# Modulated transformer block: feed-forward, bidirectional delta-rule mixer, feed-forward, final norm

A Trainium2 kernel in Tile, and a series of changes to it. Each change is traced through the code, then its result is given.

The kernel loads a 1024 by 512 activation `h` into SBUF and runs a feed-forward, a mixer with two-way scans over four chunks, a second feed-forward and a final norm. Each norm of `h` squares the rows on ScalarE, sums them by VectorE adds and by matmuls against `ones` in `rstd_bcast`, and spreads the reciprocal root back through PSUM; `ada` and `modulation` supply the shifts, scales and gates. Weights and activations are split into a high and a low float32r part, and three matmuls per tile accumulate into PSUM banks of the pools `psum`, `psum_ch` and `psx`. In the start loop eight banks gather the first eight feed-forward tiles while the modulated input is still being made. The waits come from the tiles: a reader waits for the writer, and a new tile waits until the earlier holder of its slot, or of its closed pool's space, has been used for the last time.

## The inputs

The reference program's inputs, by name, type and shape:

~~~text
x: float32 [1, 512, 1024]
c: float32 [1, 1024]
w_ada: float32 [1, 1024, 9216]
b_ada: float32 [1, 9216]
norm_ffn1: float32 [1, 1024]
w_ffn1_up: float32 [1, 1024, 5632]
w_ffn1_down: float32 [1, 2816, 1024]
norm_mix: float32 [1, 1024]
w_in: float32 [1, 1024, 7712]
conv_a: float32 [1, 3, 512]
conv_dn: float32 [1, 5, 3072]
a_log_fwd: float32 [1, 8]
dt_bias_fwd: float32 [1, 8]
a_log_bwd: float32 [1, 8]
dt_bias_bwd: float32 [1, 8]
dn_norm: float32 [1, 128]
w_a_out: float32 [1, 512, 1024]
w_b_out: float32 [1, 1024, 1024]
w_out: float32 [1, 1024, 1024]
norm_ffn2: float32 [1, 1024]
w_ffn2_up: float32 [1, 1024, 5632]
w_ffn2_down: float32 [1, 2816, 1024]
norm_final: float32 [1024]
~~~

## The kernel

This version passes the check below. Parts that the changes do not touch are left out, as marked.

~~~python
from contextlib import ExitStack
import concourse.bass as bass
import concourse.tile as tile
from concourse import mybir
from concourse._compat import with_exitstack
F32 = mybir.dt.float32
F32R = mybir.dt.float32r
I32 = mybir.dt.int32
ACT = mybir.ActivationFunctionType
ALU = mybir.AluOpType
AX = mybir.AxisListType
PSUM = bass.MemoryType.PSUM
DRAM = bass.MemoryType.DRAM
P = 128
T = 512
D = 1024
KT = D // P
FF = 2816
FT = FF // P
NC = T // P
H = 8
EPS = 1e-6
WOFF = 600
SL, NL, RAW, ZB, CP, FLB = 5, 5, 3, 1, 6, 2
RAW0, WF0 = 5, 3
E8 = 8
HP = 300
ACC, TP, CH = 3, 1, 2
A1, M1 = 50, 18
GROUPS = ((0, 1, 2), (3, 4, 5), (6, 7))
WT = 2
EMIT = """
b0*10 z b1*3 b2 b1*4 b2*2 z b1*2 b4 b2*2 b3*2 p1 b3*3 b2 b3 p1 b2 i0 z p1 b4*2 s1 b4 b2 b3 b4 b3 b1
b4 b3 b4*2 p0 z p1 b4 s1*2 p2 s0 s1*2 z p1 p0 s1 b4 i1 s1 p2 s0 p2 s1 s2 b2 b6 z b6 p2 s0 s2 p0 b5 z
b6*2 p2 b5 g b6 z b7 b6 s0 b6 b7 p5 b6 p4 b3 b6 g*2 p4 s2 s0 p3 s2 p0 p4 b2 p5 g p3 p4 p5 s3 b5 s2 g
# ... lines 36 to 39 left out
EMIT = [t for x in EMIT for t in [x.split("*")[0]] * int((x + "*1").split("*")[1])]
# ... lines 41 to 64 left out
):
    nc = tc.nc
    pe, act, dve, pool = nc.tensor, nc.scalar, nc.vector, nc.gpsimd
    def open_pool(stack, name, bufs=1, **kw):
        if "space" not in kw:
            kw["reuse_waits"] = "tile"
        return stack.enter_context(tc.tile_pool(name=name, bufs=bufs, **kw))
# ... lines 72 to 74 left out
    upool = open_pool(ctx, "upool")
    sm = {}
    lead = {}
    psum = open_pool(ctx, "psum", bufs=ACC, space=PSUM)
    psx = open_pool(ctx, "psx", bufs=1, space=PSUM)
    psum_ch = open_pool(ctx, "psum_ch", bufs=CH, space=PSUM)
    def bank(tag="acc", pool_=None):
        return (pool_ or psum).tile([P, 512], F32, tag=tag, name=tag, **({"bufs": TP} if tag == "tp" else {}))
    def idle_work(n):
        ps = bank()
        for i in range(n):
            pe.matmul(ps[:, 0:P], ident[:], ones[:], start=True, stop=True)
    ones = const.tile([P, P], F32, name="ones")
    pool.memset(ones[:], 1.0)
    ident = const.tile([P, P], F32, name="ident")
    pool.affine_select(out=ident[:], in_=ones[:], pattern=[[-1, P]], compare_op=ALU.is_equal,
                       fill=0.0, base=0, channel_multiplier=1)
    mhalf = const.tile([P, 32], F32, name="mhalf")
    pool.memset(mhalf[:], -0.5)
    first = ExitStack()
    start = ExitStack()
    start.enter_context(tc.high_priority(1000))
    sm["p"] = open_pool(first, "small", bufs=2, side="right")
    h = open_pool(first, "big", side="right").tile([P, KT, T], F32, tag="big", name="h")
    sp0 = open_pool(start, "start")
    crow = sp0.tile([1, 2, T], F32, name="crow")
    tw = sp0.tile([P, 1], F32, name="tw")
    nc.scalar.dma_start(crow[:].rearrange("p a b -> p (a b)"), cT)
    for k in range(0, KT, 2):
        nc.sync.dma_start(h[:, k : k + 2, :], xT[:, k : k + 2, :])
    b_sb = const.tile([P, 72], F32, name="b_sb")
    nc.scalar.dma_start(b_sb[:], b_ada)
    nw = const.tile([P, 4, KT], F32, name="nw")
    nc.scalar.dma_start(nw[:], norms)
    act.activation(out=tw[:], in_=mhalf[:, 0:1], func=ACT.Silu)
    ssum = [sm["p"].tile([P, T], F32, tag="ssum", bufs=1, name="ssum"), None]
    for k in range(KT):
        if k == 0:
            act.activation(out=ssum[0][:], in_=h[:, k, :], func=ACT.Square)
            continue
        sq = sp0.tile([P, T], F32, tag="sq0", bufs=4, name="sq0")
        act.activation(out=sq[:], in_=h[:, k, :], func=ACT.Square)
        if k == KT - 1:
            ssum[1] = sq
        else:
            dve.tensor_add(ssum[0][:], ssum[0][:], sq[:])
    cs = sm["p"].tile([P, D], F32, tag="cs", bufs=1, name="cs")
    for i in range(2):
        ps = bank("o", psx) if i else bank("ch", psum_ch)
        pe.matmul(ps[:], ones[0:1, :], crow[:, i, :], start=True, stop=True)
        act.activation(out=cs[:, T * i : T * i + T], in_=ps[:], func=ACT.Silu)
    idle_work(14)
    part = const.tile([P, 72], F32, name="part")
    mod = const.tile([P, 72], F32, name="mod")
    ga = const.tile([P, 3, KT], F32, name="ga")
    def ada(n, sp=None):
        raw = (sp or wraw).tile([P, D], F32, tag="raw", name="raw")
        nc.sync.dma_start(raw[:], w_ada[n])
        dve.scalar_tensor_tensor(out=raw[:], in0=raw[:], scalar=1.0, in1=cs[:], op0=ALU.mult, op1=ALU.mult,
                                 accum_out=part[:, n : n + 1])
    def modulation(a, b, step=1):
        dve.tensor_add(mod[:, a:b:step], part[:, a:b:step], b_sb[:, a:b:step])
    def mod_scale(i, a=0, b=KT):
        dve.scalar_tensor_tensor(out=ga[:, i, a:b], in0=mod[:, 24 * i + 8 + a : 24 * i + 8 + b], scalar=1.0,
                                 in1=nw[:, i, a:b], op0=ALU.add, op1=ALU.mult)
    def mod_gate(i):
        dve.tensor_scalar(out=mod[:, 24 * i + 16 : 24 * i + 24], in0=mod[:, 24 * i + 16 : 24 * i + 24],
                          scalar1=0.5, scalar2=None, op0=ALU.mult)
    def weight(src, nk, sp=None):
        sp = sp or wsp
        with tc.high_priority(WOFF):
            raw = wraw.tile([P, nk, P], F32, tag="raw", name="raw")
            nc.sync.dma_start(raw[:], src)
            parts = []
            for k in range(0, nk, 4):
                n = min(4, nk - k)
                hi = sp.tile([P, n, P], F32R, tag="hi", name="hi")
                act.copy(hi[:], raw[:, k : k + n, :])
                lo = sp.tile([P, n, P], F32R, tag="lo", name="lo")
                dve.tensor_sub(lo[:], raw[:, k : k + n, :], hi[:].bitcast(F32))
                parts.append((hi, lo))
        return parts
    def product_steps(ps, w, rhs, k0, nk, first, last, t0=0, t1=T):
        rh, rl = rhs
        for k in range(nk):
            a, b = first and k == 0, last and k == nk - 1
            wh, wl = (x[:, k % 4, :] for x in w[k // 4])
            pe.matmul(ps[:, t0:t1], wh, rh[:, k0 + k, t0:t1], start=a, stop=False)
            pe.matmul(ps[:, t0:t1], wl, rh[:, k0 + k, t0:t1], start=False, stop=False)
            pe.matmul(ps[:, t0:t1], wh, rl[:, k0 + k, t0:t1], start=False, stop=b)
            yield
    def product(*args):
        for _ in product_steps(*args):
            pass
    def split(hi, lo, src):
        act.copy(hi, src)
        dve.tensor_sub(lo, src, hi.bitcast(F32))
    def square_in(sums, hk, k, t0=0, t1=T):
        if k == 0:
            act.activation(out=sums[0][:, t0:t1], in_=hk, func=ACT.Square)
            return
        sq = sm["p"].tile([P, t1 - t0], F32, tag="sq", name="sq")
        act.activation(out=sq[:], in_=hk, func=ACT.Square)
        if k == KT - 1:
            sums[1] = sq
        else:
            dve.tensor_add(sums[0][:, t0:t1], sums[0][:, t0:t1], sq[:])
    def new_sums():
        return [sm["p"].tile([P, T], F32, tag="ssum", bufs=1, name="ssum"), None]
    def rstd_bcast(sums, t0, t1, tag, keep=0):
        n = (t1 - t0) // P
        ps = bank("tp", psx)
        for i in range(n):
            pe.matmul(ps[:, i : i + 1], sums[0][:, t0 + i * P : t0 + (i + 1) * P], ones[:, 0:1], start=True,
                      stop=len(sums) == 1)
            if len(sums) == 2:
                pe.matmul(ps[:, i : i + 1], sums[1][:, i * P : (i + 1) * P], ones[:, 0:1], start=False, stop=True)
        if keep:
            idle_work(keep)
        ms = sm["p"].tile([P, NC], F32, tag="ms", name="ms")
        dve.tensor_scalar(out=ms[:, 0:n], in0=ps[:, 0:n], scalar1=1.0 / D, scalar2=EPS, op0=ALU.mult,
                          op1=ALU.add)
        rs = sm["p"].tile([P, NC], F32, tag="rs", name="rs")
        pool.tensor_tensor(out=rs[:, 0:n], in0=ms[:, 0:n], in1=mhalf[:, 0:n], op=ALU.pow)
        bc = bank(tag, psx)
        for i in range(n):
            pe.matmul(bc[:, i * P : i * P + P], rs[:, i : i + 1].to_broadcast([P, P]), ident[:], start=True, stop=True)
        return bc
    def new_u():
        return (upool.tile([P, KT, T], F32R, tag="uh", name="uh"), upool.tile([P, KT, T], F32R, tag="ul", name="ul"))
    def modulated(u, h, i, t0, t1, bc):
        uh, ul = u
        for k in range(KT):
            t = sm["p"].tile([P, t1 - t0], F32, tag="t", name="t")
            sh = mod[:, 24 * i + k : 24 * i + k + 1]
            dve.scalar_tensor_tensor(out=t[:], in0=h[:, k, t0:t1], scalar=ga[:, i, k : k + 1],
                                     in1=bc[:, 0 : t1 - t0], op0=ALU.mult, op1=ALU.mult)
            act.activation(out=uh[:, k, t0:t1], in_=t[:], func=ACT.Identity, bias=sh)
            dve.scalar_tensor_tensor(out=ul[:, k, t0:t1], in0=t[:], scalar=sh,
                                     in1=uh[:, k, t0:t1].bitcast(F32), op0=ALU.add, op1=ALU.subtract)
    HALVES = ((0, T // 2, "kq"), (T // 2, T, "o"))
    def residual(ws, rhs, gate, h, res, ssum, after, hp=0, tail=1, hook=None):
        def close(m, ps, r, t0, t1):
            dve.scalar_tensor_tensor(out=h[:, m, t0:t1], in0=ps[:, t0:t1], scalar=gate[:, m : m + 1],
                                     in1=r[:, t0:t1], op0=ALU.mult, op1=ALU.add)
            square_in(ssum, h[:, m, t0:t1], m, t0, t1)
        for m in range(KT - tail):
            ps, r = bank(), res(m)
            for i, (w, k0, nk, first, last) in enumerate(ws(m)):
                product(ps, weight(w, nk), rhs, k0, nk, first, last)
                if hook:
# ... lines 226 to 228 left out
        for m in range(KT - tail, KT):
            ww = [(weight(w, nk, lead["p"]), k0, nk, f, l) for w, k0, nk, f, l in ws(m)]
            held.append((m, ww, [bank()] * 2 if tail > 1 else [bank(), bank()], res(m)))
        def half(i):
            for m, ww, ps, r in held:
                for w, k0, nk, f, l in ww:
                    yield from product_steps(ps[i], w, rhs, k0, nk, f, l, *HALVES[i][:2])
        todo = [half(0), half(1)]
        for i, (t0, t1, tag) in enumerate(HALVES):
            for _ in todo[i]:
                pass
            with tc.high_priority(hp * i):
                for m, ww, ps, r in held:
                    close(m, ps[i], r, t0, t1)
                bc = rstd_bcast(ssum, t0, t1, tag)
            after(t0, t1, bc)
    def ffn(st, u, h, wu, wd, gate0, ssum, after, early=None, hook=None, hook2=None, hp=0, base=0):
        gp = open_pool(st, "gp")
        tp = open_pool(st, "ftp", bufs=2)
        gh = gp.tile([P, FT, T], F32R, name="gh")
        gl = gp.tile([P, FT, T], F32R, name="gl")
        if early is None:
            base = 4
            early = [bank() if m < 3 else bank("ch", psum_ch) for m in range(4)]
            ws = [weight(wu[m], KT, lead["p"]) for m in range(4)]
            for t0, t1, tag in HALVES:
                for w, ps in zip(ws, early):
                    product(ps, w, u, 0, KT, True, True, t0, t1)
        ne = len(early)
        for j in range(FT):
            ps = []
            for s in range(2):
                i = 2 * j + s - ne
                if i < 0:
                    ps.append(early[i])
                    continue
                ps.append(bank())
                product(ps[-1], weight(wu[i + base], KT), u, 0, KT, True, True)
                if hook:
                    hook(i)
            sa = tp.tile([P, T], F32, tag="sa", name="sa")
# ... lines 270 to 272 left out
        residual(lambda m: [(wd[m, :, k0 : k0 + nk, :], k0, nk, k0 == 0, k0 == 16) for k0, nk in ((0, 8), (8, 8), (16, 6))],
                 (gh, gl), mod[:, gate0 : gate0 + KT], h, lambda m: h[:, m, :], ssum, after, hp, hook=hook2)
    def mixer(st, u, h, post):
        uh, ul = u
# ... lines 277 to 279 left out
        hsave = scr.tile([P, KT, T], F32, tag="hsave", name="hsave")
        nc.scalar.dma_start(hsave[:], h[:])
        ybd = scr.tile([P, H, T], F32, tag="ybd", name="ybd")
        pad = scr.tile([P, KT, T], F32, tag="pad", name="pad")
        yad = scr.tile([P, 4, T], F32, tag="yad", name="yad")
        zd = scr.tile([P, H, T], F32, tag="zd", name="zd")
        gtd = scr.tile([P, 16, T], F32, tag="gtd", name="gtd")
        early, made, yb, away = {}, set(), [], []
        def project(i):
            made.add(i)
            if i in early:
                return early[i]
            ps = bank()
            product(ps, weight(w_in[i], KT), u, 0, KT, True, True)
            return ps
        dn = ExitStack()
# ... lines 296 to 298 left out
        with ExitStack() as dd:
            beta = dnc.tile([P, NC, 16], F32, name="beta")
            G = dnc.tile([P, 2, NC, H], F32, name="G")
            eG = dnc.tile([P, 2, NC, H], F32, name="eG")
            dt = open_pool(dd, "dt")
            tri = dt.tile([P, 2, P], F32, name="tri")
            pool.affine_select(out=tri[:, 0, :], in_=ones[:], pattern=[[1, P]], compare_op=ALU.is_ge,
                               fill=0.0, base=0, channel_multiplier=-1)
            pool.affine_select(out=tri[:, 1, :], in_=ones[:], pattern=[[-1, P]], compare_op=ALU.is_ge,
                               fill=0.0, base=0, channel_multiplier=1)
            raw = dt.tile([P, KT, 32], F32, tag="bar", name="bar")
            nc.sync.dma_start(raw[:], w_ba)
            bw = dt.tile([P, KT, 64], F32R, name="bw")
            split(bw[:, :, 0:32], bw[:, :, 32:64], raw[:])
            sel = dt.tile([64, 32], F32, name="sel")
            dve.tensor_add(sel[:], ident[0:64, 0:32], ident[0:64, 32:64])
            lp = open_pool(dd, "mlead", bufs=6)
            ew = {i: weight(w_in[i], KT, lp) for i in (12, 20, 28)}
            ps = bank("ch", psum_ch)
            def early_half(t0, t1):
                for i, w in ew.items():
                    if t0 == 0:
                        early[i] = bank()
                    product(early[i], w, u, 0, KT, True, True, t0, t1)
            for t0, t1 in ((0, T // 2), (T // 2, T)):
                for k in range(KT):
                    pe.matmul(ps[0:64, t0:t1], bw[:, k, :], uh[:, k, t0:t1], start=k == 0, stop=False)
                    pe.matmul(ps[0:64, t0:t1], bw[:, k, :], ul[:, k, t0:t1], start=False, stop=k == KT - 1)
                if t0 == 0:
                    early_half(t0, t1)
            bat = dt.tile([64, T], F32, tag="bat", name="bat")
            act.copy(bat[:], ps[0:64, :])
            ps = bank("tp", psx)
            for c in range(NC):
                pe.matmul(ps[:, 32 * c : 32 * c + 32], bat[:, P * c : P * c + P], sel[:], start=True, stop=True)
            tb = ps[:, 0 : 32 * NC].rearrange("p (c x) -> p c x", c=NC)
            act.activation(out=beta[:], in_=tb[:, :, 0:16], func=ACT.Sigmoid)
            x = dt.tile([P, NC, 16], F32, tag="spx", name="spx")
            dve.tensor_tensor(out=x[:], in0=tb[:, :, 16:32],
                              in1=hp_sb[:, 1, :].unsqueeze(1).to_broadcast([P, NC, 16]), op=ALU.add)
            nea = dt.tile([P, 16], F32, tag="nea", name="nea")
            act.activation(out=nea[:], in_=hp_sb[:, 0, :], func=ACT.Exp)
            e = dt.tile([P, NC, 16], F32, tag="spe", name="spe")
            act.activation(out=e[:], in_=x[:], func=ACT.Abs)
            act.activation(out=e[:], in_=e[:], func=ACT.Exp, scale=-1.0)
            s = dt.tile([P, NC, 16], F32, tag="sps", name="sps")
            dve.tensor_scalar(out=s[:], in0=e[:], scalar1=2.0, scalar2=None, op0=ALU.add)
            dve.reciprocal(s[:], s[:])
            dve.tensor_mul(s[:], s[:], e[:])
            s2 = dt.tile([P, NC, 16], F32, tag="sp2", name="sp2")
            dve.tensor_mul(s2[:], s[:], s[:])
            dve.tensor_scalar(out=e[:], in0=s2[:], scalar1=1.0 / 17, scalar2=None, op0=ALU.mult)
            for n in (15, 13, 11, 9, 7, 5, 3):
                dve.scalar_tensor_tensor(out=e[:], in0=e[:], scalar=1.0 / n, in1=s2[:], op0=ALU.add,
                                         op1=ALU.mult)
            dve.scalar_tensor_tensor(out=e[:], in0=e[:], scalar=1.0, in1=s[:], op0=ALU.add, op1=ALU.mult)
            dve.tensor_scalar(out=x[:], in0=x[:], scalar1=0.0, scalar2=None, op0=ALU.max)
            dve.scalar_tensor_tensor(out=x[:], in0=e[:], scalar=2.0, in1=x[:], op0=ALU.mult, op1=ALU.add)
            g = dt.tile([P, 2, NC, H], F32, tag="g", name="g")
            for d in range(2):
                dve.scalar_tensor_tensor(
                    out=g[:, d], in0=x[:, :, d * H : d * H + H], scalar=-1.0,
                    in1=nea[:, d * H : d * H + H].unsqueeze(1).to_broadcast([P, NC, H]),
                    op0=ALU.mult, op1=ALU.mult)
            ps = bank("tp", psx)
            for d in range(2):
                pe.matmul(ps[:, 32 * d : 32 * d + 32], tri[:, d, :], g[:, d].rearrange("p c h -> p (c h)"),
# ... lines 366 to 370 left out
            gt = dt.tile([64, P], F32, tag="gt", name="gt")
            act.copy(gt[:], ps[0:64, 0:P])
            grow = scr.tile([H, 2, NC * P], F32, tag="grow", name="grow")
            nc.sync.dma_start(grow[:].rearrange("h d (c p) -> (d c) h p", p=P), gt[:])
            early_half(T // 2, T)
        with dn:
            slot = open_pool(dn, "slot", bufs=SL)
            t64 = [[one.tile([P, 8, 64], F32, name=f"t64_{i}{z}") for z in range(2)] for i in range(2)]
# ... lines 379 to 381 left out
            def taps(acc, src, w, n):
                mid = n // 2
                act.activation(out=acc[:], in_=src[:], func=ACT.Copy, scale=w[:, mid : mid + 1])
                for i in range(n):
                    o = i - mid
                    lo, hi = max(0, -o), T - max(0, o)
                    if o:
                        dve.scalar_tensor_tensor(out=acc[:, lo:hi], in0=src[:, lo + o : hi + o],
                                                 scalar=w[:, i : i + 1], in1=acc[:, lo:hi], op0=ALU.mult,
                                                 op1=ALU.add)
            def short_conv(i):
                ps = project(12 + i)
                acc = cp.tile([P, T], F32, tag="cacc", name="cacc")
                taps(acc, ps, cvd_sb[:, i], 5)
                return acc
            def build(hd, s):
# ... lines 398 to 400 left out
                E = [wk.tile([P, NC, P], F32, tag="E", bufs=4, name=x) for x in ("ef", "eb")]
# ... lines 402 to 407 left out
                qT = s["qT"] = slot.tile([P, T], F32, tag="qT", name="qT")
                act.activation(out=qT[:], in_=cq[:], func=ACT.Silu)
                kT = s["kT"] = slot.tile([P, T], F32, tag="kT", name="kT")
# ... lines 411 to 414 left out
                ss = slot.tile([P, 2, NC], F32, tag="ss", name="ss")
                junk = one.tile([P, P], F32, tag="junk", name="junk")
                def tok(src, dst, sq, tag="tp"):
                    ps = bank(tag, psx)
                    for c in range(NC):
                        pe.transpose(ps[:, c * P : c * P + P], src[:, c * P : c * P + P], ident[:])
                    if dst is not None:
                        act.copy(dst[:].rearrange("p c x -> p (c x)"), ps[:])
                    if sq is not None:
                        for c in range(NC):
                            act.activation(out=junk[:], in_=ps[:, c * P : c * P + P] if dst is None else dst[:, c, :],
                                           func=ACT.Square, accum_out=ss[:, sq, c : c + 1])
                kt = s["kt"] = slot.tile([P, NC, P], F32, tag="kt", name="kt")
                tok(kT, kt, 0)
                vt = s["vt"] = slot.tile([P, NC, P], F32, tag="vt", name="vt")
# ... lines 430 to 432 left out
                st_ = s["st"] = slot.tile([P, 8, 8], F32, tag="st", name="st")
# ... lines 434 to 470 left out
                nl = s["nl"] = slot.tile([P, 2, NC, P], F32, tag="nl", bufs=NL, name="nl")
                at = s["at"] = slot.tile([P, 2, NC, P], F32, tag="at", name="at")
# ... lines 473 to 493 left out
            def invert(heads):
                nb = 32 * len(heads)
                dl = scr.tile([4, P, 8, P], F32, tag="dl", name="dl")
                for i, s in enumerate(heads):
                    nc.sync.dma_start(dl[i], s["nl"][:].rearrange("p d c x -> p (d c) x"))
                A = one.tile([nb, 32, 32], F32, tag="A", name="A")
# ... lines 500 to 507 left out
                for j in range(1, 31):
                    n = 31 - j
                    tmp = one.tile([nb, 240], F32, tag="tmp", name="tmp")
# ... lines 511 to 515 left out
                da = scr.tile([P, 32, 32], F32, tag="da", name="da")
                nc.sync.dma_start(da[0:nb], A[:])
                return da
            def place(i, s, da, j):
                th, tht = t64[i]
                for b in range(4):
                    lo = 32 * j + 8 * b
                    co = 32 * (b % 2)
                    nc.sync.dma_start(th[32 * b : 32 * b + 32, :, co : co + 32],
                                      da[lo : lo + 8].rearrange("n r x -> r n x"))
                return merge(s, t64[i])
            def merge(s, tt):
# ... lines 528 to 533 left out
                w = one.tile([P, 8, 32], F32, tag="w", bufs=2, name="w")
# ... lines 535 to 561 left out
                w2 = one.tile([64, 8, 64], F32, tag="w2", bufs=2, name="w2")
# ... lines 563 to 574 left out
                def sc(x, lo):
                    return x[lo : lo + 64].unsqueeze(2).to_broadcast([64, NC, 64])
# ... lines 577 to 588 left out
            def scan(hd, s):
                kT, kt, vt, qT, at, f = (s[n] for n in ("kT", "kt", "vt", "qT", "at", "f"))
                ys, Ss = [{}, {}], [{}, {}]
                for step in range(NC):
                    for d in range(2):
                        c = step if d == 0 else NC - 1 - step
                        n = d * NC + c
                        S = Ss[d].get(c)
                        r = vt[:, c, :]
                        if S is not None:
                            ps = bank("ch", chp)
                            pe.matmul(ps[:, 0:P], kT[:, c * P : c * P + P], S[:], start=True, stop=True)
                            rt = wk.tile([P, P], F32, tag="r", bufs=4, name="r")
# ... lines 602 to 606 left out
                        y = ys[d][c] = wk.tile([P, P], F32, tag="y", bufs=16, name="y")
# ... lines 608 to 611 left out
                        if step < NC - 1:
                            yw = wk.tile([P, P], F32, tag="yw", bufs=4, name="yw")
# ... lines 614 to 617 left out
                            Sn = Ss[d][c + (1 if d == 0 else -1)] = wk.tile([P, P], F32, tag="S", bufs=12, name="S")
# ... lines 619 to 624 left out
                on = wk.tile([P, NC, P], F32, tag="on", bufs=1, name="on")
# ... lines 626 to 630 left out
                for d in range(2):
                    pq = bank("ch", chp)
                    for c in Ss[d]:
                        pe.matmul(pq[:, c * P : c * P + P], qT[:, c * P : c * P + P], Ss[d][c][:], start=True,
                                  stop=True)
                    for c in Ss[d]:
                        dve.scalar_tensor_tensor(out=on[:, c, :], in0=pq[:, c * P : c * P + P],
                                                 scalar=eG[:, d, c, hd : hd + 1], in1=on[:, c, :],
                                                 op0=ALU.mult, op1=ALU.add)
                yield
                rr = wk.tile([P, 2, NC], F32, tag="rr", name="rr")
                junk = one.tile([P, P], F32, tag="junk", name="junk")
# ... lines 643 to 645 left out
                dve.scalar_tensor_tensor(out=rr[:, 0], in0=rr[:, 0], scalar=1.0 / P, in1=rr[:, 1], op0=ALU.mult,
                                         op1=ALU.add)
                pool.tensor_tensor(out=rr[:, 1], in0=rr[:, 0], in1=mhalf[:, 0:NC], op=ALU.pow)
                for c in range(NC):
                    dve.tensor_scalar(out=on[:, c, :], in0=on[:, c, :], scalar1=rr[:, 1, c : c + 1],
                                      scalar2=None, op0=ALU.mult)
                yield
                ps = bank("tp", psx)
                for c in range(NC):
                    pe.transpose(ps[:, c * P : c * P + P], on[:, c, :], ident[:])
                while "z" not in s:
                    next(fill["z"])
                z = wk.tile([P, T], F32, tag="z", bufs=ZB, name="z")
                nc.scalar.dma_start(z[:], zd[:, hd, :])
                dve.scalar_tensor_tensor(out=z[:], in0=ps[:], scalar=dn_w[:, 0:1], in1=z[:],
                                         op0=ALU.mult, op1=ALU.mult)
                if len(made) < 60:
                    nc.scalar.dma_start(ybd[:, hd, :], z[:])
                    away.append(hd)
                else:
                    if not yb:
                        yb.extend(new_u())
                    split(yb[0][:, hd, :], yb[1][:, hd, :], z[:])
            chp = psum_ch
            S = [{} for _ in range(H)]
            def zgate(hd):
                pz = project(36 + hd)
                z = cp.tile([P, T], F32, tag="fl", bufs=FLB, name="zg")
                act.activation(out=z[:], in_=pz[:], func=ACT.Silu)
                nc.scalar.dma_start(zd[:, hd, :], z[:])
                S[hd]["z"] = True
                yield
            def branch_a(i):
                pv, pc = project(8 + i), project(4 + i)
                t = cp.tile([P, T], F32, tag="cacc", name="prea")
                acc = cp.tile([P, T], F32, tag="fl", bufs=FLB, name="acca")
                act.copy(acc[:], pv[:])
                dve.tensor_mul(t[:], pc[:], acc[:])
                yield
                taps(acc, t, cva_sb[:, i], 3)
                pb = project(i)
                dve.tensor_mul(acc[:], pb[:], acc[:])
                nc.scalar.dma_start(yad[:, i, :], acc[:])
                yield
            def gate(i):
                pg = project(44 + i)
                acc = cp.tile([P, T], F32, tag="fl", bufs=FLB, name="gacc")
                act.copy(acc[:], pg[:])
                nc.scalar.dma_start(gtd[:, i, :], acc[:])
                yield
            def branch_a_out():
                names = ("qT", "kT", "kt", "vt")
                yah = [slot.tile([P, T], F32R, tag=names[i], name="yah") for i in range(4)]
                yal = [slot.tile([P, T], F32R, tag=names[i], name="yal") for i in range(4)]
                for i in range(4):
                    ya = cp.tile([P, T], F32, tag="fl", bufs=FLB, name="ya")
                    nc.scalar.dma_start(ya[:], yad[:, i, :])
                    split(yah[i][:], yal[i][:], ya[:])
                for m in range(KT):
                    pa = bank()
                    (wh, wl), = weight(w_ao[m], 4)
                    for k in range(4):
                        pe.matmul(pa[:], wh[:, k, :], yah[k][:], start=k == 0, stop=False)
                        pe.matmul(pa[:], wl[:, k, :], yah[k][:], start=False, stop=False)
                        pe.matmul(pa[:], wh[:, k, :], yal[k][:], start=False, stop=k == 3)
                    acc = cp.tile([P, T], F32, tag="fl", bufs=FLB, name="pacc")
                    act.copy(acc[:], pa[:])
                    nc.scalar.dma_start(pad[:, m, :], acc[:])
                    yield
            def branch_b():
                while away:
                    i = away.pop(0)
                    t = cp.tile([P, T], F32, tag="cacc", name="yb")
                    nc.scalar.dma_start(t[:], ybd[:, i, :])
                    if not yb:
                        yb.extend(new_u())
                    split(yb[0][:, i, :], yb[1][:, i, :], t[:])
                    yield
            def chained(gens):
                for g in gens:
                    yield from g
# ... lines 727 to 729 left out
            def done(t):
                return t in live and live[t] is None
            def advance(t):
                kind, i = t[0], int(t[1:] or 0)
                if kind == "y" and (len(made) < 60 or not away):
                    return
                if kind in fill:
# ... lines 737 to 744 left out
                if t not in live:
                    g = i if kind == "i" else [i in x for x in GROUPS].index(True)
                    before = {"b": [], "i": [f"b{x}" for x in GROUPS[g]], "p": [f"p{i - 2}"] * (i > 1) + [f"i{g}"],
                              "s": [f"s{i - 2}"] * (i > 1) + [f"p{i}"]}[kind]
# ... lines 749 to 761 left out
        with ExitStack() as mg:
            sm["p"] = open_pool(post, "small2", bufs=2, side="right")
            h2 = open_pool(post, "big2", side="right").tile([P, KT, T], F32, name="h2")
            ssum = new_sums()
            lead2 = open_pool(post, "lead2", bufs=6, side="right")
            mw = open_pool(mg, "mw", bufs=2)
            mp = open_pool(mg, "mp")
            ybh, ybl = yb
            mh = mp.tile([P, KT, T], F32R, name="mh")
            ml = mp.tile([P, KT, T], F32R, name="ml")
            for m in range(KT):
                sa = mw.tile([P, T], F32, tag="sa", name="msa")
                nc.scalar.dma_start(sa[:], gtd[:, m, :])
                act.activation(out=sa[:], in_=sa[:], func=ACT.Sigmoid)
                pa = mw.tile([P, T], F32, tag="pa", name="mpa")
                nc.scalar.dma_start(pa[:], pad[:, m, :])
                dve.tensor_mul(sa[:], sa[:], pa[:])
                sb = mw.tile([P, T], F32, tag="sb", name="msb")
                nc.scalar.dma_start(sb[:], gtd[:, KT + m, :])
                act.activation(out=sb[:], in_=sb[:], func=ACT.Sigmoid)
                pb = bank()
                product(pb, weight(w_bo[m], KT), (ybh, ybl), 0, KT, True, True)
                dve.tensor_mul(sb[:], sb[:], pb[:])
                dve.tensor_add(sa[:], sa[:], sb[:])
                split(mh[:, m, :], ml[:, m, :], sa[:])
            def saved(m):
                hm = mw.tile([P, T], F32, tag="hm", bufs=4, name="hm")
                nc.scalar.dma_start(hm[:], hsave[:, m, :])
                return hm
            lead["p"] = open_pool(mg, "wlead", bufs=2 * WT)
            u2 = new_u()
            residual(lambda m: [(w_o[m], 0, KT, True, True)], (mh, ml), mod[:, 40:48], h2, saved, ssum,
                     lambda *t: modulated(u2, h2, 2, *t), tail=WT)
            lead["p"] = lead2
        return u2, h2, ssum
    lead["p"] = open_pool(first, "lead", bufs=6, side="right")
    u = new_u()
    bc = rstd_bcast(ssum, 0, T, "kq", 9)
    idle_work(6)
    bs = sp0.tile([P, T], F32, name="bs")
    act.copy(bs[:], bc[:])
    sp1 = open_pool(start, "start_raw", bufs=RAW0)
    b1 = sp0.tile([P, KT], F32, name="b1")
    dve.tensor_scalar(out=b1[:], in0=b_sb[:, KT : 2 * KT], scalar1=1.0, scalar2=None, op0=ALU.add)
    def scale_shift(k):
        ada(KT + k, sp1)
        dve.scalar_tensor_tensor(out=ga[:, 0, k : k + 1], in0=part[:, KT + k : KT + k + 1], scalar=b1[:, k : k + 1],
                                 in1=nw[:, 0, k : k + 1], op0=ALU.add, op1=ALU.mult)
        ada(k, sp1)
        modulation(k, k + 1)
    scale_shift(0)
    for k in range(KT):
        if k + 1 < KT:
            scale_shift(k + 1)
        raw = sp1.tile([P, E8, P], F32, tag="wf", bufs=WF0, name="wf")
        nc.sync.dma_start(raw[:], w1f[k])
        wh = sp1.tile([P, E8, P], F32R, tag="wfh", bufs=2, name="wfh")
        act.copy(wh[:], raw[:])
        sh = mod[:, k : k + 1]
        t = sp0.tile([P, T], F32, tag="t", bufs=2, name="t")
        dve.scalar_tensor_tensor(out=t[:], in0=h[:, k, :], scalar=ga[:, 0, k : k + 1], in1=bs[:] if k else bc[:],
                                 op0=ALU.mult, op1=ALU.mult)
        uh, ul = u[0][:, k, :], u[1][:, k, :]
        act.activation(out=uh, in_=t[:], func=ACT.Identity, bias=sh)
        dve.scalar_tensor_tensor(out=ul, in0=t[:], scalar=sh, in1=uh.bitcast(F32), op0=ALU.add, op1=ALU.subtract)
        wl = sp1.tile([P, E8, P], F32R, tag="wfl", bufs=2, name="wfl")
        dve.tensor_sub(wl[:], raw[:], wh[:].bitcast(F32))
        if k == 0:
            early = [bank() for _ in range(ACC)] + [bank("ch", psum_ch) for _ in range(CH)]
            early += [bank(x, psx) for x in ("o", "kq", "tp")]
        terms = ((wh, uh), (wh, ul), (wl, uh))
        steps = [(m, i) for i in range(3) for m in range(E8)] if k == 0 else [(m, i) for m in range(E8) for i in range(3)]
        for m, i in steps:
            pe.matmul(early[m][:], terms[i][0][:, m, :], terms[i][1], start=k == 0 and i == 0,
                      stop=k == KT - 1 and i == 2)
    dn_w = const.tile([P, 1], F32, name="dn_w")
    nc.scalar.dma_start(dn_w[:], dnn)
    cva_sb = const.tile([P, 4, 3], F32, name="cva_sb")
    nc.scalar.dma_start(cva_sb[:], cva)
    cvd_sb = const.tile([P, 24, 5], F32, name="cvd_sb")
    nc.scalar.dma_start(cvd_sb[:], cvd)
    hp_sb = const.tile([P, 2, 16], F32, name="hp_sb")
    nc.scalar.dma_start(hp_sb[:], hp.unsqueeze(0).to_broadcast([P, 2, 16]))
    start.close()
    csd = open_pool(ctx, "csd", space=DRAM).tile([P, D], F32, name="csd")
    def spread(a, b, j0, j1, then):
        def hook(j):
            if j0 <= j < j1:
                for n in range(a + (b - a) * (j - j0) // (j1 - j0), a + (b - a) * (j + 1 - j0) // (j1 - j0)):
                    ada(n)
                    if n == 23:
                        modulation(16, 24)
                        mod_gate(0)
                if j == j1 - 1:
                    then()
        return hook
    def mixer_ready():
        modulation(24, 64)
        nc.sync.dma_start(csd[:], cs[:])
        mod_scale(1)
        mod_scale(2)
    def last_ready():
        modulation(64, 72)
        mod_gate(2)
    u1 = u
    with ExitStack() as st:
        u2 = new_u()
        ffn(st, u1, h, w1u, w1d, 16, ssum, lambda *t: modulated(u2, h, 1, *t), early,
            spread(16, A1, 0, 2 * FT - E8, lambda: None), spread(A1, 64, 0, M1, mixer_ready))
    first.close()
    with ExitStack() as st:
        u, h, ssum = mixer(st, u2, h, ctx)
    def final(t0, t1, bc):
        for k in range(KT):
            dve.scalar_tensor_tensor(out=h[:, k, t0:t1], in0=h[:, k, t0:t1], scalar=nw[:, 3, k : k + 1],
                                     in1=bc[:, 0 : t1 - t0], op0=ALU.mult, op1=ALU.mult)
            if k % 2:
                (nc.sync, nc.scalar)[k // 2 % 2].dma_start(out[:, k - 1 : k + 1, t0:t1], h[:, k - 1 : k + 1, t0:t1])
    with ExitStack() as st:
        cs = open_pool(st, "cs2").tile([P, D], F32, name="cs2")
        nc.scalar.dma_start(cs[:], csd[:])
        ffn(st, u, h, w2u, w2d, 64, ssum, final, hook=spread(64, 72, 8, 2 * FT - 8, last_ready), hp=HP)
def _layout(i):
    import numpy as np
    def a(name):
        return np.asarray(i[name])
    def cols(v):
        return v.reshape(-1, P).T
    def tiles(w):
        k, n = w.shape
        return w.reshape(k // P, P, n // P, P).transpose(2, 1, 0, 3)
    def up(w):
        t = tiles(w)
        return np.stack([t[:FT], t[FT:]], axis=1).reshape(2 * FT, P, KT, P)
# ... lines 896 to 924 left out
def kernel(**inputs):
# ... lines 926 to 928 left out
    arrays = _layout(inputs)
    nc = bacc.Bacc("TRN2", target_bir_lowering=False, num_devices=1)
    aps = [
        nc.dram_tensor(k, v.shape, mybir.dt.from_np(v.dtype), kind="ExternalInput").ap()
        for k, v in arrays.items()
    ]
    out = nc.dram_tensor("out", (P, KT, T), F32, kind="ExternalOutput").ap()
# ... lines 936 to 941 left out
~~~

## The check

Each version is built for the chip and then run in the instruction-level simulator with its race detector on. The run must end, and the outputs must be finite and agree with the reference within bounds. A version can fail by a data race (a PSUM bank conflict among them), a semaphore race, a deadlock, NaN or inf, wrong values, a read of memory that it has not written, or a refusal by the build. The simulator fills memory that was never written with NaN and refuses most reads of bytes that still belong to an earlier tile. Tile gives a tile its slot at its first write; tiles of one tag take their slots in the order in which the code first writes them, while other ready work may be reordered; a deadlock over slots is found when the kernel is built.

## Change 1, to the kernel above

~~~diff
--- before.py
+++ after.py
@@ -801,18 +801,10 @@
     bs = sp0.tile([P, T], F32, name="bs")
     act.copy(bs[:], bc[:])
     sp1 = open_pool(start, "start_raw", bufs=RAW0)
-    b1 = sp0.tile([P, KT], F32, name="b1")
-    dve.tensor_scalar(out=b1[:], in0=b_sb[:, KT : 2 * KT], scalar1=1.0, scalar2=None, op0=ALU.add)
-    def scale_shift(k):
-        ada(KT + k, sp1)
-        dve.scalar_tensor_tensor(out=ga[:, 0, k : k + 1], in0=part[:, KT + k : KT + k + 1], scalar=b1[:, k : k + 1],
-                                 in1=nw[:, 0, k : k + 1], op0=ALU.add, op1=ALU.mult)
-        ada(k, sp1)
-        modulation(k, k + 1)
-    scale_shift(0)
+    early = [bank() for _ in range(ACC)] + [bank("ch", psum_ch) for _ in range(CH)] + [bank(x, psx) for x in ("o", "kq", "tp")]
     for k in range(KT):
-        if k + 1 < KT:
-            scale_shift(k + 1)
+        for n in (8 + k, k):
+            ada(n, sp1)
         raw = sp1.tile([P, E8, P], F32, tag="wf", bufs=WF0, name="wf")
         nc.sync.dma_start(raw[:], w1f[k])
         wh = sp1.tile([P, E8, P], F32R, tag="wfh", bufs=2, name="wfh")
~~~

The change drops `b1` and `scale_shift`, calls `ada(8 + k)` and `ada(k)` directly in each round of the start loop, and adds a list of `early` banks ahead of that loop. Two things are to be checked: whether the `early` banks requested before the loop and again at `k == 0` fit the PSUM slots, and whether `ga[:, 0, k]` and `mod[:, k]` are written before the loop reads them.

The list ahead of the loop names 3 tiles of `acc`, 2 of `ch` and one each of `o`, `kq` and `tp`. A tile takes its slot at its first write, and no line writes those eight: at `k == 0` the name `early` is bound to eight new tiles before `pe.matmul(early[m][:]` runs. The new eight meet 3, 2, 1, 1 and 1 slots, so every bank can be had.

`ada` writes `raw` and `part[:, n : n + 1]` and nothing else. Row 0 of `ga` had its writer inside `scale_shift`, which is gone. The other writer is `mod_scale`, called only as `mod_scale(1)` and `mod_scale(2)` in `mixer_ready`, for rows 1 and 2. Round 0 computes `t` with `scalar=ga[:, 0, k : k + 1]`, a column of `ga` that nothing has written.

`mod[:, k : k + 1]` has lost its `modulation` call too. It is read as `bias=sh` by the activation that takes `t` as input, so the read of `ga` comes first.

Verdict: it reads memory that it has not written, or goes out of bounds.

Result: the version read memory that it had not written, or went out of bounds.

~~~text
RuntimeError: Attempt to read data for sbuf tensor ga_150 (id: 25) accessed memory that's uninitialized
~~~

## Change 2, to the kernel above

~~~diff
--- before.py
+++ after.py
@@ -107,15 +107,15 @@
     nw = const.tile([P, 4, KT], F32, name="nw")
     nc.scalar.dma_start(nw[:], norms)
     act.activation(out=tw[:], in_=mhalf[:, 0:1], func=ACT.Silu)
-    ssum = [sm["p"].tile([P, T], F32, tag="ssum", bufs=1, name="ssum"), None]
+    ssum = [sm["p"].tile([P, T], F32, tag="ssum", bufs=1, name="ssum")]
     for k in range(KT):
         if k == 0:
             act.activation(out=ssum[0][:], in_=h[:, k, :], func=ACT.Square)
             continue
         sq = sp0.tile([P, T], F32, tag="sq0", bufs=4, name="sq0")
         act.activation(out=sq[:], in_=h[:, k, :], func=ACT.Square)
-        if k == KT - 1:
-            ssum[1] = sq
+        if k >= KT - 2:
+            ssum.append(sq)
         else:
             dve.tensor_add(ssum[0][:], ssum[0][:], sq[:])
     cs = sm["p"].tile([P, D], F32, tag="cs", bufs=1, name="cs")
@@ -184,11 +184,10 @@
     def rstd_bcast(sums, t0, t1, tag, keep=0):
         n = (t1 - t0) // P
         ps = bank("tp", psx)
-        for i in range(n):
-            pe.matmul(ps[:, i : i + 1], sums[0][:, t0 + i * P : t0 + (i + 1) * P], ones[:, 0:1], start=True,
-                      stop=len(sums) == 1)
-            if len(sums) == 2:
-                pe.matmul(ps[:, i : i + 1], sums[1][:, i * P : (i + 1) * P], ones[:, 0:1], start=False, stop=True)
+        for j, sq in enumerate(sums):
+            for i in range(n):
+                o = i * P if j else t0 + i * P
+                pe.matmul(ps[:, i : i + 1], sq[:, o : o + P], ones[:, 0:1], start=j == 0, stop=j == len(sums) - 1)
         if keep:
             idle_work(keep)
         ms = sm["p"].tile([P, NC], F32, tag="ms", name="ms")
@@ -817,6 +816,8 @@
         nc.sync.dma_start(raw[:], w1f[k])
         wh = sp1.tile([P, E8, P], F32R, tag="wfh", bufs=2, name="wfh")
         act.copy(wh[:], raw[:])
+        modulation(k, k + 9, 8)
+        mod_scale(0, k, k + 1)
         sh = mod[:, k : k + 1]
         t = sp0.tile([P, T], F32, tag="t", bufs=2, name="t")
         dve.scalar_tensor_tensor(out=t[:], in0=h[:, k, :], scalar=ga[:, 0, k : k + 1], in1=bs[:] if k else bc[:],
~~~

The change keeps the last two squares as separate entries of `ssum`, makes `rstd_bcast` loop over sums outside and columns inside, and recomputes `mod` and `ga` in the start loop. Two things are to be checked: whether each column of `ps` in `rstd_bcast` ends as the total of all entries of `sums`, and whether the repeated `modulation` and `mod_scale` leave `mod` and `ga` at the right values.

In `rstd_bcast`, entry 0 starts columns 0 to 3 with `start=True`. The Trainium skill's page on PSUM says such a matmul clears the written-bits of the whole bank, so only column 3 keeps its bit. Entry 1 overwrites columns 0 to 2, losing `sums[0]`. That is a fault met only when the kernel runs. `modulation(k, k + 9, 8)` and `mod_scale` write `mod` columns `k` and `k + 8` and `ga[:, 0, k]` from finished `part`, so `mod` and `ga` are right.

`ssum` now has three entries and goes on to `ffn`. There `square_in` replaces `sums[1]`; `sums[2]` stays the last `sq0` tile of `sp0`, so `residual`'s `rstd_bcast` reads it after `start.close()`. Until then its space is held.

`gp` opens next on that side, and `gh`, 22 × 512 × 4 = 45,056 bytes, covers `sp0`. With `reuse_waits` set, `gh` waits for that read, which follows products over `gh`. Two rounds fill both `sa` slots, the third waits, the 3 `acc` banks fill unread, then `hi` and `raw` stall: a deadlock.

Verdict: it deadlocks.

Result: the version deadlocked.

~~~text
DeadlockException: Deadlock detected!
Tile sa_594 (needed by I-595, InstActivation from kernel.py::269) is waiting for a slot of tag 'sa' (without tag= or offset=, a tile's tag is its name) of pool 'ftp' (bufs=2); all of that tag's slots are held by sa_584, sa_589.
Tile acc_720 (needed by I-731, InstMatmult from kernel.py::162) is waiting for a slot of tag 'acc' (without tag= or offset=, a tile's tag is its name) of pool 'psum' (bufs=3); all of that tag's slots are held by acc_604, acc_639, acc_682.
Tile hi_770 (needed by I-771, InstTensorCopy from kernel.py::152) is waiting for a slot of tag 'hi' (without tag= or offset=, a tile's tag is its name) of pool 'wsp' (bufs=3); all of that tag's slots are held by hi_723, hi_727, hi_766.
[cut]
~~~

## Change 3, to the kernel above

~~~diff
--- before.py
+++ after.py
@@ -797,26 +797,20 @@
     lead["p"] = open_pool(first, "lead", bufs=6, side="right")
     u = new_u()
     bc = rstd_bcast(ssum, 0, T, "kq", 9)
-    idle_work(6)
+    idle_work(8)
     bs = sp0.tile([P, T], F32, name="bs")
     act.copy(bs[:], bc[:])
     sp1 = open_pool(start, "start_raw", bufs=RAW0)
-    b1 = sp0.tile([P, KT], F32, name="b1")
-    dve.tensor_scalar(out=b1[:], in0=b_sb[:, KT : 2 * KT], scalar1=1.0, scalar2=None, op0=ALU.add)
-    def scale_shift(k):
-        ada(KT + k, sp1)
-        dve.scalar_tensor_tensor(out=ga[:, 0, k : k + 1], in0=part[:, KT + k : KT + k + 1], scalar=b1[:, k : k + 1],
-                                 in1=nw[:, 0, k : k + 1], op0=ALU.add, op1=ALU.mult)
-        ada(k, sp1)
-        modulation(k, k + 1)
-    scale_shift(0)
+    early = [bank() for _ in range(ACC)] + [bank("ch", psum_ch) for _ in range(CH)] + [bank(x, psx) for x in ("o", "kq", "tp")]
     for k in range(KT):
-        if k + 1 < KT:
-            scale_shift(k + 1)
+        for n in (8 + k, k):
+            ada(n, sp1)
         raw = sp1.tile([P, E8, P], F32, tag="wf", bufs=WF0, name="wf")
         nc.sync.dma_start(raw[:], w1f[k])
         wh = sp1.tile([P, E8, P], F32R, tag="wfh", bufs=2, name="wfh")
         act.copy(wh[:], raw[:])
+        modulation(k, k + 9, 8)
+        mod_scale(0, k, k + 1)
         sh = mod[:, k : k + 1]
         t = sp0.tile([P, T], F32, tag="t", bufs=2, name="t")
         dve.scalar_tensor_tensor(out=t[:], in0=h[:, k, :], scalar=ga[:, 0, k : k + 1], in1=bs[:] if k else bc[:],
~~~

The change replaces `scale_shift` with direct `ada`, `modulation` and `mod_scale` calls in each round of the start loop, requests `early` banks before it, and lengthens an `idle_work`. Two things are to be checked: whether `mod` columns `k` and `k + 8` and `ga[:, 0, k]` are complete before round `k` reads them, and whether requesting `early` both before the loop and at `k == 0` leaves every bank obtainable.

Round `k` calls `ada` for `8 + k` and `k`, whose `accum_out` fills `part` at those two columns. `modulation(k, k + 9, 8)` takes the slice from `k` to `k + 8` in steps of 8, which is columns `k` and `k + 8`, and adds `b_sb`. `mod_scale(0, k, k + 1)` reads `mod` at `8 + k` and writes `ga[:, 0, k]` as `(mod + 1) * nw`. All of this is traced ahead of `t` and of `bias=sh`, so both reads wait for these writers. The value equals the earlier `(part + b1) * nw` up to rounding.

The first eight `early` tiles are never written, because the list is rebuilt at `k == 0` before any matmul; they take no slot. The rebuilt eight need 3 `acc`, 2 `ch`, `o`, `kq` and `tp`, as many as there are. `kq` is held by `bc`, whose last reader makes `t` in round 0; `tp` by the sums that `ms` reads; `ch` and `o` by the banks behind `cs`; `acc` by the three `idle_work` banks, which nothing reads. None of those readers needs an `early` bank, so each slot comes free.

Verdict: it passes the check.

Result: the version passed the check.

## Change 4, on top of change 3

~~~diff
--- before.py
+++ after.py
@@ -107,15 +107,15 @@
     nw = const.tile([P, 4, KT], F32, name="nw")
     nc.scalar.dma_start(nw[:], norms)
     act.activation(out=tw[:], in_=mhalf[:, 0:1], func=ACT.Silu)
-    ssum = [sm["p"].tile([P, T], F32, tag="ssum", bufs=1, name="ssum"), None]
+    ssum = [sm["p"].tile([P, T], F32, tag="ssum", bufs=1, name="ssum")]
     for k in range(KT):
         if k == 0:
             act.activation(out=ssum[0][:], in_=h[:, k, :], func=ACT.Square)
             continue
         sq = sp0.tile([P, T], F32, tag="sq0", bufs=4, name="sq0")
         act.activation(out=sq[:], in_=h[:, k, :], func=ACT.Square)
-        if k == KT - 1:
-            ssum[1] = sq
+        if k >= KT - 2:
+            ssum.append(sq)
         else:
             dve.tensor_add(ssum[0][:], ssum[0][:], sq[:])
     cs = sm["p"].tile([P, D], F32, tag="cs", bufs=1, name="cs")
@@ -184,11 +184,10 @@
     def rstd_bcast(sums, t0, t1, tag, keep=0):
         n = (t1 - t0) // P
         ps = bank("tp", psx)
-        for i in range(n):
-            pe.matmul(ps[:, i : i + 1], sums[0][:, t0 + i * P : t0 + (i + 1) * P], ones[:, 0:1], start=True,
-                      stop=len(sums) == 1)
-            if len(sums) == 2:
-                pe.matmul(ps[:, i : i + 1], sums[1][:, i * P : (i + 1) * P], ones[:, 0:1], start=False, stop=True)
+        for j, sq in enumerate(sums):
+            for i in range(n):
+                o = i * P if j else t0 + i * P
+                pe.matmul(ps[:, i : i + 1], sq[:, o : o + P], ones[:, 0:1], start=j == 0, stop=j == len(sums) - 1)
         if keep:
             idle_work(keep)
         ms = sm["p"].tile([P, NC], F32, tag="ms", name="ms")
~~~

The change leaves the last two squares as separate entries of `ssum` and makes `rstd_bcast` run through all columns for one entry before taking the next. Two things are to be checked: whether the `sq0` tiles held in `ssum` keep their slots until `rstd_bcast` has read them, and whether every column of `ps` still holds its earlier partial sum when the next entry's matmul reaches it.

Seven `sq0` tiles pass through 4 slots; those of `k` = 6 and 7 stay in `ssum` as entries 1 and 2, and they keep their slots for the first `rstd_bcast`. But the same list goes to `ffn`. `square_in` puts its own tile at `sums[1]` and never touches `sums[2]`, so `residual`'s `rstd_bcast` reads the old `sq0` tile again, after `start.close()`.

`gp` is the next SBUF pool on that side. `gh` takes 22 × 512 × 4 = 45,056 bytes per partition, more than all of `sp0`, and under `reuse_waits` it waits for that tile's last reader. That reader follows matmuls on sums which `close` makes from products over `gh`. With `gh` blocked, two rounds hold both `sa` slots, a third `sa` waits, unread banks fill the 3 `acc` slots, and `hi` and `raw` queue behind. Nothing can move.

The partial sums fail as well: by the Trainium skill's page on PSUM each `start=True` clears the bank's bits, so entry 1 overwrites columns 0 to 2. The deadlock comes earlier, at the build.

Verdict: it deadlocks.

Result: the version deadlocked.

~~~text
DeadlockException: Deadlock detected!
Tile sa_586 (needed by I-587, InstActivation from kernel.py::269) is waiting for a slot of tag 'sa' (without tag= or offset=, a tile's tag is its name) of pool 'ftp' (bufs=2); all of that tag's slots are held by sa_576, sa_581.
Tile acc_712 (needed by I-723, InstMatmult from kernel.py::162) is waiting for a slot of tag 'acc' (without tag= or offset=, a tile's tag is its name) of pool 'psum' (bufs=3); all of that tag's slots are held by acc_596, acc_631, acc_674.
Tile hi_762 (needed by I-763, InstTensorCopy from kernel.py::152) is waiting for a slot of tag 'hi' (without tag= or offset=, a tile's tag is its name) of pool 'wsp' (bufs=3); all of that tag's slots are held by hi_715, hi_719, hi_758.
[cut]
~~~

## Change 5, on top of change 3

~~~diff
--- before.py
+++ after.py
@@ -107,15 +107,15 @@
     nw = const.tile([P, 4, KT], F32, name="nw")
     nc.scalar.dma_start(nw[:], norms)
     act.activation(out=tw[:], in_=mhalf[:, 0:1], func=ACT.Silu)
-    ssum = [sm["p"].tile([P, T], F32, tag="ssum", bufs=1, name="ssum"), None]
+    ssum = [sm["p"].tile([P, T], F32, tag="ssum", bufs=1, name="ssum")]
     for k in range(KT):
         if k == 0:
             act.activation(out=ssum[0][:], in_=h[:, k, :], func=ACT.Square)
             continue
         sq = sp0.tile([P, T], F32, tag="sq0", bufs=4, name="sq0")
         act.activation(out=sq[:], in_=h[:, k, :], func=ACT.Square)
-        if k == KT - 1:
-            ssum[1] = sq
+        if k >= KT - 2:
+            ssum.append(sq)
         else:
             dve.tensor_add(ssum[0][:], ssum[0][:], sq[:])
     cs = sm["p"].tile([P, D], F32, tag="cs", bufs=1, name="cs")
@@ -184,11 +184,10 @@
     def rstd_bcast(sums, t0, t1, tag, keep=0):
         n = (t1 - t0) // P
         ps = bank("tp", psx)
-        for i in range(n):
-            pe.matmul(ps[:, i : i + 1], sums[0][:, t0 + i * P : t0 + (i + 1) * P], ones[:, 0:1], start=True,
-                      stop=len(sums) == 1)
-            if len(sums) == 2:
-                pe.matmul(ps[:, i : i + 1], sums[1][:, i * P : (i + 1) * P], ones[:, 0:1], start=False, stop=True)
+        for j, sq in enumerate(sums):
+            for i in range(n):
+                o = i * P if j else t0 + i * P
+                pe.matmul(ps[:, i : i + 1], sq[:, o : o + P], ones[:, 0:1], start=j == 0, stop=j == len(sums) - 1)
         if keep:
             idle_work(keep)
         ms = sm["p"].tile([P, NC], F32, tag="ms", name="ms")
@@ -820,9 +819,6 @@
         dve.scalar_tensor_tensor(out=ul, in0=t[:], scalar=sh, in1=uh.bitcast(F32), op0=ALU.add, op1=ALU.subtract)
         wl = sp1.tile([P, E8, P], F32R, tag="wfl", bufs=2, name="wfl")
         dve.tensor_sub(wl[:], raw[:], wh[:].bitcast(F32))
-        if k == 0:
-            early = [bank() for _ in range(ACC)] + [bank("ch", psum_ch) for _ in range(CH)]
-            early += [bank(x, psx) for x in ("o", "kq", "tp")]
         terms = ((wh, uh), (wh, ul), (wl, uh))
         steps = [(m, i) for i in range(3) for m in range(E8)] if k == 0 else [(m, i) for m in range(E8) for i in range(3)]
         for m, i in steps:
~~~

The change keeps the last two squares as separate `ssum` entries, reorders the matmuls of `rstd_bcast` to entry by entry, and leaves only the `early` request that precedes the start loop. Two things are to be checked: whether the matmuls with `start=False` add to the partial sums in their columns of `ps`, and whether `bc` is fully read before the `early` tile of tag `kq` takes its bank.

The entry loop starts columns 0, 1, 2 and 3 of one bank in turn. The Trainium skill's page on PSUM states that a starting matmul clears the written-bits of its whole bank, so after column 3 only that bit is set, and entry 1 overwrites columns 0 to 2. This loses `sums[0]` there, but only a running kernel would show it.

`bc` is read by `act.copy(bs[:], bc[:])` and by round 0's `t`. The `early` tile of `kq` takes its slot at its first matmul, which needs `uh`, made from `t`. That order holds.

`ssum` carries a third entry into `ffn`. `square_in` replaces the list entry `sums[1]` alone, so `residual`'s `rstd_bcast` still reads the last `sq0` tile of the closed `sp0`. `gh`, 45,056 bytes in the pool opened next on that side, covers `sp0` and waits under `reuse_waits` for that read; the read waits for sums from products over `gh`. Both `sa` slots stay held, the next `sa` waits, the 3 `acc` slots fill, and `hi` and `raw` stall. The circle is closed.

Verdict: it deadlocks.

Result: the version deadlocked.

~~~text
DeadlockException: Deadlock detected!
Tile sa_578 (needed by I-579, InstActivation from kernel.py::269) is waiting for a slot of tag 'sa' (without tag= or offset=, a tile's tag is its name) of pool 'ftp' (bufs=2); all of that tag's slots are held by sa_568, sa_573.
Tile acc_704 (needed by I-715, InstMatmult from kernel.py::162) is waiting for a slot of tag 'acc' (without tag= or offset=, a tile's tag is its name) of pool 'psum' (bufs=3); all of that tag's slots are held by acc_588, acc_623, acc_666.
Tile hi_754 (needed by I-755, InstTensorCopy from kernel.py::152) is waiting for a slot of tag 'hi' (without tag= or offset=, a tile's tag is its name) of pool 'wsp' (bufs=3); all of that tag's slots are held by hi_707, hi_711, hi_750.
[cut]
~~~
